# A change to a kernel

A Trainium2 kernel in raw Bass. Each change is traced through the code before it is run; then its result is given, and at the end why.

## The inputs

From the reference program:

~~~python
D_MODEL = 1024
BATCH = 1
SEQ = 1024
DEPTH = 1
DEC_BATCH = 8
DEC_SEQ = 8
PAST_LEN = 8192
PAGE_SIZE = 128
D_MIX = D_MODEL
A_WIDTH = D_MIX // 2
B_WIDTH = D_MIX - A_WIDTH
A_HEADS = 4
A_HEAD_DIM = A_WIDTH // A_HEADS
CHUNK = 128
B_GROUPS = 4
B_GROUP_DIM = B_WIDTH // B_GROUPS
POOL_WINDOWS = (2, 4, 8, 16)
POOL_STATE = max(POOL_WINDOWS) - 1
N_EXPERT_GROUPS = 4
EXPERTS_PER_GROUP = 8
N_EXPERTS = N_EXPERT_GROUPS * EXPERTS_PER_GROUP
TOP_K = 2
D_EXPERT = D_MODEL // 2
MOE_BLOCK = 128
EPS = 1e-6
kernel_name = "hymba_gmlp_pool_hmoe_step"
_drawn_inputs = setup_inputs
def setup_inputs(seed: int = 0) -> dict:
    key = jax.random.key(seed)
    ks = jax.random.split(key, 24)
    f = jnp.float32
    nrm = lambda k, shape, s: jax.random.normal(k, shape, f) * s
    return {
        "x_prompt": nrm(ks[0], (BATCH, SEQ, D_MODEL), 1.0),
        "x_sample": nrm(ks[1], (DEC_BATCH, DEC_SEQ, D_MODEL), 1.0),
        "state_pool": nrm(ks[2], (DEPTH, DEC_BATCH, POOL_STATE, B_WIDTH), 1.0),
        "norm1_g": 1.0 + nrm(ks[3], (DEPTH, D_MODEL), 0.02),
        "w_in": nrm(ks[4], (DEPTH, D_MODEL, 2 * A_WIDTH + B_WIDTH), D_MODEL ** -0.5),
        "a_norm_g": 1.0 + nrm(ks[5], (DEPTH, A_WIDTH), 0.02),
        "a_norm_b": nrm(ks[6], (DEPTH, A_WIDTH), 0.02),
        "a_ws": nrm(ks[7], (DEPTH, A_HEADS, CHUNK, CHUNK), 0.5 * CHUNK ** -0.5),
        "a_bs": 1.0 + nrm(ks[8], (DEPTH, A_HEADS, CHUNK), 0.1),
        "b_w": nrm(ks[9], (DEPTH, B_GROUPS, B_GROUP_DIM, B_GROUP_DIM), B_GROUP_DIM ** -0.5),
        "b_scale": 1.0 + nrm(ks[10], (DEPTH, B_WIDTH), 0.1),
        "w_out": nrm(ks[11], (DEPTH, D_MIX, D_MODEL), D_MIX ** -0.5),
        "norm2_g": 1.0 + nrm(ks[12], (DEPTH, D_MODEL), 0.02),
        "r1_w": nrm(ks[13], (DEPTH, D_MODEL, N_EXPERT_GROUPS), D_MODEL ** -0.5),
        "r1_b": nrm(ks[14], (DEPTH, N_EXPERT_GROUPS), 0.01),
        "r2_w": nrm(ks[15], (DEPTH, N_EXPERT_GROUPS, D_MODEL, EXPERTS_PER_GROUP), D_MODEL ** -0.5),
        "r2_b": nrm(ks[16], (DEPTH, N_EXPERT_GROUPS, EXPERTS_PER_GROUP), 0.01),
        "exp_w1": nrm(ks[17], (DEPTH, N_EXPERTS, D_MODEL, D_EXPERT), D_MODEL ** -0.5),
        "exp_w3": nrm(ks[18], (DEPTH, N_EXPERTS, D_MODEL, D_EXPERT), D_MODEL ** -0.5),
        "exp_w2": nrm(ks[19], (DEPTH, N_EXPERTS, D_EXPERT, D_MODEL), D_EXPERT ** -0.5),
        "normf_g": 1.0 + nrm(ks[20], (D_MODEL,), 0.02),
    }
def setup_inputs(seed=0):
    import zlib
    import numpy as np
    out = dict(_drawn_inputs(seed))
    spreads = {}
    factors = {'a_norm_g': 21.225,
     'a_norm_b': 21.122,
     'r1_b': 10.583,
     'normf_g': 25.609,
     'r2_b': 7.808,
     'norm2_g': 2.796}
    for name, (base, spread) in spreads.items():
        noise = np.random.default_rng([zlib.crc32(name.encode()), seed]).standard_normal(out[name].shape)
        drawn = base * np.exp(spread * noise) if base else spread * noise
        out[name] = __import__('jax').numpy.asarray(drawn.astype(out[name].dtype))
    for name, factor in factors.items():
        out[name] = (out[name] * factor).astype(out[name].dtype)
    return out
~~~

## The kernel

This version passes the check below. Parts that the changes do not touch are left out, as marked.

~~~python
from contextlib import ExitStack
import concourse.bass as bass
from concourse import mybir
P = 128
D = 1024
SEQ = 1024
NS = 64
DEC, DSEQ = 8, 8
T = SEQ + NS
NT = SEQ // P + 1
KD = D // P
AW = 512
HEADS = GROUPS = 4
STATE = 15
WINDOWS = (2, 4, 8, 16)
TAIL = 32
NG, NE, EPG = 4, 32, 8
NR = NG + NE
# ... lines 19 to 28 stand in the diff
NEWTON = -1.0 / (2 * 4 * 1024)
BIG = 1.0e30
NOWHERE = 1 << 14
LASTSLOT = NE * (REG - P) + NE - 1
F32 = mybir.dt.float32
I32 = mybir.dt.int32
# ... lines 35 to 37 left out
AX = mybir.AxisListType.X
def reached(eng, sem, n):
    if not isinstance(n, int) or n > 0:
        eng.wait_ge(sem, n)
def not_first(h, s=0):
    return not (isinstance(h, int) and h == 0) or s > 0
def build(nc, x_prompt, x_sample, state_pool, norm1_g, w_in, a_norm_g, a_norm_b, ws_sht, bs_th,
# ... lines 45 to 48 left out
    with ctx:
        def sb(name, shape, dt=F32):
            return ctx.enter_context(nc.sbuf_tensor(name, shape, dt))
        def sem(name):
            return ctx.enter_context(nc.semaphore(name))
# ... lines 54 to 57 left out
        xres = sb("xres", [P, NT, D])
# ... lines 59 to 62 left out
        ident = sb("ident", [P, P])
# ... lines 64 to 68 left out
        state = sb("state", [P, AW])
# ... lines 70 to 76 left out
        g2t = sb("g2t", [P, KD])
# ... lines 78 to 84 left out
        crow = sb("crow", [P, NG + NE + MAXO + OVER])
        ids = sb("ids", [P, NT, 2, 2], I32)
        base = sb("base", [P, NE])
# ... lines 88 to 99 left out
        junk = sb("junk", [P, D])
        ss1 = sb("ss1", [P, 4])
        ss2 = sb("ss2", [P, 4])
        ssf = sb("ssf", [P, 4, NT])
        lnst = sb("lnst", [P, 16])
        logits = sb("logits", [P, NR])
        ra = sb("ra", [P, 3 * NG])
        rv = sb("rv", [P, 8])
        rm = sb("rm", [P, NE])
        oh = [sb(f"oh{c}", [P, NE]) for c in range(2)]
        mk = sb("mk", [P, NE])
        rs = sb("rs", [P, NE])
        rd = sb("rd", [P, NT, NG])
        vd = sb("vd", [P, NT])
# ... lines 114 to 124 stand in the diff
        gslot = [sb(f"gslot{s}", [P, 1]) for s in range(2)]
        xg = [sb(f"xg{s}", [P, D]) for s in range(2)]
        oidx = sb("oidx", [P, 2], I32)
        xT = hT
        s1 = u
        hh = v
        hhT = poolT
        s1T = u[:, 0:KF * CAP].rearrange("p (j n) -> p j n", n=CAP)
        ys = [xn, xn2]
        x3 = [big[:, j * D:(j + 1) * D] for j in range(NT)]
        filler = xg[0][:, 0:NE * REG * 2 // P].bitcast(I32)
        ps = ctx.enter_context(nc.psum_tensor("ps", [P, 8, 512], F32))
        wide = ps[:, 0:2, :].rearrange("p a (k n) -> p (a k) n", n=P)
        up1 = ps[:, 2, 0:KF * CAP].rearrange("p (j n) -> p j n", n=CAP)
        up3 = ps[:, 3, 0:KF * CAP].rearrange("p (j n) -> p j n", n=CAP)
# ... lines 140 to 150 left out
        x2_stored = sem("x2_stored")
# ... lines 152 to 192 left out
        filled = sem("filled")
        wst_masked = sem("wst_masked")
        p7_stored = sem("p7_stored")
        outs = sem("outs")
# ... lines 197 to 202 stand in the diff
        rank_taken = sem("rank_taken")
        dest_ready = sem("dest_ready")
        table_stored = sem("table_stored")
        gate_exp = sem("gate_exp")
        gate_step = sem("gate_step")
        plan_step = sem("plan_step")
        plan_ready = sem("plan_ready")
        tabs_in = sem("tabs_in")
        chunk_in = [sem(f"chunk_in{c}") for c in range(2 * CH)]
        used = sem("used")
        gidx_ready = sem("gidx_ready")
        sidx_ready = sem("sidx_ready")
        pidx_ready = sem("pidx_ready")
        gate_in = [sem(f"gate_in{s}") for s in range(2)]
        rows_in = [sem(f"rows_in{s}") for s in range(2)]
        rows_out = [sem(f"rows_out{s}") for s in range(2)]
        xgT_done = sem("xgT_done")
        xgT_ready = sem("xgT_ready")
        silu_done = sem("silu_done")
        hhT_ready = sem("hhT_ready")
        y_ready = sem("y_ready")
# ... lines 224 to 238 left out
        x3_in = [sem(f"x3_in{j}") for j in range(NT)]
# ... lines 240 to 242 left out
        rs3 = sem("rs3")
        rs3_step = sem("rs3_step")
        y_out = sem("y_out")
        LAST = NT - 1
# ... lines 247 to 252 stand in the diff
            with eng.Fori(2, LAST - 1) as i:
                step(i, "mid", "mid", "mid", "mid")
            step(LAST - 1, "mid", "mid", "mid", "sample")
            step(LAST, "sample", "mid", "mid", None)
# ... lines 257 to 260 left out
        def _(sp):
# ... lines 262 to 268 left out
            def chunk_src(e, c):
                half = c % 2
                if c < 4:
                    w = (exp_w1, exp_w3)[c // 2]
                    return w[0, e].rearrange("(p k) n -> p (k n)", k=KD)[:, half * CHW:(half + 1) * CHW]
                return exp_w2[0, e, half * 2 * P:(half + 1) * 2 * P, :].rearrange("(k p) n -> p k n", p=P)
            def chunk_dst(n, c):
                return chunk[n] if c < 4 else chunk[n].rearrange("p (k n) -> p k n", k=2)
            sp.dma_start(xres[:, 0, :], xp[0:P, :]).then_inc(in_x0, 16)
            sp.dma_start(ident[:, :], c_ident).then_inc(in_first, 16)
            sp.dma_start(g1t[:, :], norm1_g[0].rearrange("(p k) -> p k", k=KD)).then_inc(in_first, 16)
# ... lines 280 to 289 left out
            sp.dma_start(xres[:, 1, :], xp[P:2 * P, :]).then_inc(in_x1, 16)
# ... lines 291 to 304 left out
            load_late(state[0:DEC * STATE, :], state_pool[0].rearrange("b s c -> (b s) c"))
# ... lines 306 to 311 left out
            sp.dma_start(xres[:, 2:NT - 1, :],
                         xp[2 * P:SEQ, :].rearrange("(j p) d -> p j d", p=P)).then_inc(in_x, 16)
            sp.dma_start(xres[0:NS, NT - 1, :], x_sample.rearrange("b s d -> (b s) d")).then_inc(in_x, 16)
            sp.dma_start(pool_s[0, :, 0:STATE - DSEQ, :],
                         state_pool[0, :, DSEQ:STATE, :]).then_inc(state_moved, 16)
            sp.wait_ge(filler_step, 3)
            sp.dma_start(slot_table.rearrange("(p q) c -> p (q c)", p=P), filler).then_inc(in_filler, 16)
# ... lines 319 to 325 stand in the diff
                             xres[0:m, i, :]).then_inc(x2_stored, 16)
                reached(sp, x2n_ready, i + 1)
                sp.dma_start(h2_rows[bass.ts(i, P), :] if m == P else h2_rows[SEQ:T, :],
                             xn2[0:m, :]).then_inc(h2_stored, 16)
            with sp.Fori(0, LAST - 1) as i:
# ... lines 331 to 334 left out
            sp.wait_ge(p_copied, NT)
            for b in range(DEC):
                sp.dma_start(pool_s[0, b, STATE - DSEQ:STATE, :],
                             p[b * DSEQ:(b + 1) * DSEQ, :]).then_inc(outs, 16)
            sp.wait_ge(v_ready, NT)
# ... lines 340 to 357 stand in the diff
            sp.wait_ge(gate_step, 4)
            sp.dma_start(gate_rows.rearrange("(p c) o -> p (c o)", p=P),
                         gates.rearrange("p j c -> p (j c)")).then_inc(gates_stored, 16)
            for s in range(2):
# ... lines 362 to 368 stand in the diff
            over = sp.value_load(plan[0:1, 2 * MAXO:2 * MAXO + 1], min_val=0, max_val=MAXO)
            with sp.If(over > 0):
                with sp.Fori(0, over) as g:
                    e = sp.value_load(plan[0:1, bass.ds(g, 1)], min_val=0, max_val=NE - 1)
                    sp.wait_ge(ov_free, g + 1)
                    for c in range(CH):
                        sp.dma_start(chunk_dst(c, c), chunk_src(e, c)).then_inc(ov_w, 16)
            for s in range(2):
                sp.wait_ge(rows_out[s], 16 * (NE // 2))
            sp.wait_ge(state_moved, 16)
            sp.wait_ge(ov_free, over + 1)
            for j in range(NT):
                m = P if j < LAST else NS
                sp.dma_start(x3[j][0:m, :], x3_rows[P * j:P * j + m, :]).then_inc(x3_in[j], 16)
            for j in range(NT):
# ... lines 384 to 387 left out
            sp.wait_ge(y_stored, 16 * NT)
        @block.gpsimd
        def _(pool):
            pool.memset(wst_s[:, :, :], 0.0).then_inc(zeroed, 1)
            pool.iota(filler.rearrange("p (q c) -> p q c", c=2), pattern=[[1, NE * REG // P], [0, 2]], base=0,
                      channel_multiplier=NE * REG // P).then_inc(filled, 1)
            pool.memset(xg[1][:, :], 0.0).then_inc(filled, 1)
            pool.memset(ones[:, :], 1.0).then_inc(filled, 1)
            pool.memset(rd[:, :, :], 0.0).then_inc(filled, 1)
# ... lines 397 to 402 stand in the diff
                    pool.wait_ge(in_late, 16 * len(late))
                pool.affine_select(out=w[0:m, :, :], in_=w[0:m, :, :], compare_op=ALU.is_ge, fill=0.0,
                                   base=0, pattern=[[0, HEADS], [1, m]], channel_multiplier=-1)\
                    .then_inc(wst_masked, 1)
            pool.iota(ids[:, :, :, 1], pattern=[[2, NT], [1, 2]], base=0, channel_multiplier=2 * NT)\
# ... lines 408 to 410 left out
            for j in range(NT):
                m = P if j < LAST else NS
                pool.wait_ge(dest_ready, j + 1)
                for c in range(2):
                    pool.indirect_dma_start(
                        slot_table, bass.IndirectOffsetOnAxis(ap=dest[0:m, j, c:c + 1], axis=0),
                        ids[0:m, j, c, :], None, bounds_check=NE * REG - 1, oob_is_err=False)\
                        .then_inc(table_stored, 16)
            pool.memset(xg[0][:, :], 0.0).then_inc(filled, 1)
            pool.wait_ge(filled, 8)
            pool.wait_ge(h2_stored, 16 * NT)
            last_token, last_pair, last_row = pool.to_reg(T - 1), pool.to_reg(2 * NT * P - 1), pool.to_reg(T + P - 1)
            def gather(dst, idx, done):
                pool.indirect_dma_start(
                    dst, None, h2_rows, bass.IndirectOffsetOnAxis(ap=idx.bitcast(U32), axis=0),
                    bounds_check=last_token, oob_is_err=False).then_inc(done, 16)
            def gather_gate(dst, idx, done):
                pool.indirect_dma_start(
                    dst, None, gate_rows, bass.IndirectOffsetOnAxis(ap=idx.bitcast(U32), axis=0),
                    bounds_check=last_pair, oob_is_err=False).then_inc(done, 16)
            def scatter_add(src, idx, done):
# ... lines 432 to 474 stand in the diff
            over = pool.value_load(plan[0:1, 2 * MAXO:2 * MAXO + 1], min_val=0, max_val=MAXO)
            pool.memset(oidx[:, :], 0).then_inc(ov_free, 1)
            with pool.If(over > 0):
                with pool.Fori(0, over) as g:
                    row = pool.value_load(plan[0:1, bass.ds(g + MAXO, 1)], min_val=0, max_val=LASTSLOT)
                    turn = pool.to_reg(16 * g + 16)
                    pool.wait_ge(ov_free, g + 1)
                    pool.dma_start(oidx[:, :], slot_table[bass.ds(row, P, NE), :]).then_inc(ov_idx, 16)
                    pool.wait_ge(filled, 8)
                    pool.wait_ge(ov_idx, turn)
                    gather(xg[0][:, :], oidx[:, 0:1], ov_rows)
                    pool.wait_ge(filled, 8)
                    pool.wait_ge(ov_idx, turn)
                    gather_gate(gslot[0][:, :], oidx[:, 1:2], ov_gate)
# ... lines 489 to 493 left out
                    pool.wait_ge(ov_rows, turn)
                    pool.wait_ge(ov_out, turn)
                    pool.memset(gidx[0][:, :], 0).then_inc(ov_free, 1)
        @block.scalar
        def _(act):
# ... lines 499 to 504 left out
            def square1(i, m, x):
                reached(act, rs1, i)
                act.activation(junk[0:m, :], x, ACT.Square, accum_out=ss1[0:m, 0:1]).then_inc(sq1, 1)
            def step(i, cur, prev, pprev, nxt):
# ... lines 509 to 521 left out
                if cur:
# ... lines 523 to 533 left out
                    take(p, 4, cur, ACT.Copy).then_inc(p_copied, 1)
                    act.wait_ge(pooled, i + 1)
                    act.activation(poolT[:, :, 0:m],
                                   ps[:, 6, :].rearrange("p (g n) -> p g n", n=P)[:, :, 0:m],
                                   ACT.Copy).then_inc(poolT_ready, 1)
                    act.wait_ge(yaT_done, i + 1)
                    act.activation(yT[:, 0:HEADS, 0:m],
                                   ps[:, 5, :].rearrange("p (k n) -> p k n", n=P)[:, :, 0:m],
                                   ACT.Copy).then_inc(yaT_ready, 1)
            act.wait_ge(in_x0, 16)
            square1(0, P, xres[:, 0, :])
            pipeline(act, step)
# ... lines 546 to 565 stand in the diff
                    act.wait_ge(ov_up, 2 * g + 1)
                    act.activation(s1[:, :], ps[:, 2, :], ACT.Silu).then_inc(ov_silu, 1)
                    act.wait_ge(ov_down, g + 1)
                    act.wait_ge(ov_gate, 16 * g + 16)
                    act.activation(ys[0][:, :], ps[:, 5:7, :].rearrange("p a n -> p (a n)"), ACT.Copy,
                                   scale=gslot[0][:, 0:1]).then_inc(ov_y, 1)
            for j in range(NT):
# ... lines 573 to 577 left out
                act.activation(junk[0:m, :], x3[j][0:m, :], ACT.Square,
                               accum_out=ssf[0:m, 0, j:j + 1]).then_inc(sq3, 1)
        @block.vector
        def _(dve):
            def run(chain, step, turn, done):
                for n, op in enumerate(chain[:-1]):
                    op().then_inc(step, 1)
                    dve.wait_ge(step, (len(chain) - 1) * turn + n + 1)
                chain[-1]().then_inc(done, 1)
# ... lines 587 to 597 left out
            def norm1(i, m, x):
# ... lines 599 to 602 left out
                dve.tensor_scalar(xn[0:m, :], x, ss1[0:m, 1:2], NEWTON, ALU.mult, ALU.mult).then_inc(xn_ready, 1)
# ... lines 604 to 609 left out
            def choose(i, m):
# ... lines 611 to 615 left out
                chain = [lambda: dve.tensor_tensor(logits[0:m, :], ps[0:m, 2, 0:NR], rb[0:m, :], ALU.add),
# ... lines 617 to 637 left out
            def place(i, m):
# ... lines 639 to 642 left out
                dve.scalar_tensor_tensor(base[:, :], ps[:, 5, NE:2 * NE], float(NE), base[:, :], ALU.mult, ALU.add)\
                    .then_inc(rank_taken, 1)
# ... lines 645 to 650 left out
                last.then_inc(r2_step, 1)
                dve.wait_ge(r2_step, 4 * i + 4)
                dve.tensor_copy(dest[0:m, i, :], destf[0:m, :]).then_inc(dest_ready, 1)
            def step(i, cur, prev, pprev, nxt):
# ... lines 655 to 659 left out
                if prev:
                    m = m_of(prev)
                    dve.wait_ge(out_a, i)
                    dve.tensor_tensor(xres[0:m, i - 1, 0:512], xres[0:m, i - 1, 0:512], ps[0:m, 6, :],
                                      ALU.add).then_inc(x2a_ready, 1)
                    dve.wait_ge(out_b, i)
                    dve.tensor_tensor(xres[0:m, i - 1, 512:D], xres[0:m, i - 1, 512:D],
                                      ps[NS:P, 7, :] if prev == "sample" else ps[0:m, 7, :],
                                      ALU.add).then_inc(x2_ready, 1)
# ... lines 669 to 680 left out
                if cur:
# ... lines 682 to 692 left out
                    dve.tensor_scalar(v[0:m, :], vg[0:m, :], lnst[0:m, 6:7], lnst[0:m, 9:10],
                                      ALU.subtract, ALU.mult).then_inc(ln_step, 1)
# ... lines 695 to 698 left out
                    dve.tensor_tensor(v[0:m, :], v[0:m, :], ab[0:m, :], ALU.add).then_inc(v_ready, 1)
                if cur:
# ... lines 701 to 705 left out
                    for h in range(HEADS):
                        c = slice(h * P, (h + 1) * P)
                        last = dve.scalar_tensor_tensor(ya[0:m, c], ps[0:m, 5, c], bias[0:m, h:h + 1],
                                                        u[0:m, c], ALU.add, ALU.mult)
                    last.then_inc(ya_ready, 1)
# ... lines 711 to 722 left out
                if prev:
# ... lines 724 to 726 left out
                    dve.tensor_tensor(h2T[:, :, 0:m], wide[:, :, 0:m],
                                      g2t[:, :].unsqueeze(2).to_broadcast([P, KD, m]), ALU.mult)\
# ... lines 729 to 732 left out
            norm1(0, P, xres[:, 0, :])
            dve.wait_ge(filled, 1)
            dve.tensor_scalar(filler, filler, 5, P - 1, ALU.logical_shift_right, ALU.bitwise_and).then_inc(filler_step, 1)
            tok, pair = filler.rearrange("p (q c) -> p c q", c=2)[:, 0, :], filler.rearrange("p (q c) -> p c q", c=2)[:, 1, :]
            dve.wait_ge(filler_step, 1)
            dve.tensor_scalar(tok, tok, float(T), None, ALU.add).then_inc(filler_step, 1)
            dve.tensor_scalar(pair, pair, float(NOWHERE), None, ALU.add).then_inc(filler_step, 1)
            dve.wait_ge(in_first, 32)
# ... lines 741 to 746 stand in the diff
                 lambda: dve.scalar_tensor_tensor(g0, vd[:, :], 1.0, g0, ALU.add, ALU.mult),
# ... lines 748 to 798 stand in the diff
                with dve.Fori(0, over) as g:
                    dve.wait_ge(ov_xT, g + 1)
                    dve.tensor_tensor(xT[:, :, :], wide, g2t[:, :].unsqueeze(2).to_broadcast([P, KD, P]),
                                      ALU.mult).then_inc(ov_x, 1)
                    dve.wait_ge(ov_silu, g + 1)
                    dve.wait_ge(ov_up, 2 * g + 2)
                    dve.tensor_tensor(hh[:, :], s1[:, :], ps[:, 3, :], ALU.mult).then_inc(ov_hh, 1)
                    dve.wait_ge(ov_hT, g + 1)
                    dve.tensor_copy(hhT[:, :, :], ps[:, 4, :].rearrange("p (k n) -> p k n", n=P))\
                        .then_inc(ov_h, 1)
            def norm_tiles(turn, tiles):
                dve.wait_ge(sq3, tiles[-1] + 1)
                w = ssf[:, :, tiles[0]:tiles[-1] + 1]
                rstd(w, w[:, 0:1], 1.0 / D, rs3_step, turn, rs3, several=True)
                dve.wait_ge(rs3, turn + 1)
                for j in tiles:
                    m = P if j < LAST else NS
                    dve.scalar_tensor_tensor(x3[j][0:m, :], x3[j][0:m, :], ssf[0:m, 1, j:j + 1],
                                             gf[0:m, :], ALU.mult, ALU.mult).then_inc(y_out, 1)
            dve.memset(ssf[:, :, :], 1.0).then_inc(ssf_set, 1)
            dve.tensor_scalar(gf[:, :], gf[:, :], NEWTON, None, ALU.mult).then_inc(ssf_set, 1)
# ... lines 820 to 823 left out
        def _(pe):
            def turn(x, m, done, k=KD, bank=0):
                xs = x[0:m, :].rearrange("t (p k) -> t k p", k=k)
                for c in range(k):
                    last = pe.transpose(ps[:, bank + c // 4, (c % 4) * P:(c % 4) * P + m], xs[:, c, :],
                                        ident[0:m, 0:m])
                last.then_inc(done, 1)
            def half_tile_projections(i):
                w = AW // 2
                for bank, part, free, done in ((2, 1, v_gelu, proj_v), (3, 0, u_gelu, proj_u), (4, 2, p_copied, proj_p)):
# ... lines 834 to 836 left out
                    for k in range(KD):
                        for c in range(2):
                            last = pe.matmul(ps[c * NS:(c + 1) * NS, bank, c * w:(c + 1) * w], hT[:, k, 0:NS],
                                             win[:, k, part * AW + c * w:part * AW + (c + 1) * w],
                                             start=(k == 0), stop=(k == KD - 1), skip_group_check=True)
                    last.then_inc(done, 1)
            def half_tile_output(ks):
                for k in ks:
                    for c, done in ((0, out_a), (1, out_b)):
                        last = pe.matmul(ps[c * NS:(c + 1) * NS, 6 + c, :], yT[:, k, 0:NS],
                                         wout[:, k, c * 512:(c + 1) * 512],
                                         start=(k == 0), stop=(k == KD - 1), skip_group_check=True)
                        if k == KD - 1:
                            last.then_inc(done, 1)
            def step(i, cur, prev, pprev, nxt):
# ... lines 852 to 860 left out
                if cur:
# ... lines 862 to 865 left out
                    for bank, part, free, done in () if cur == "sample" else \
# ... lines 867 to 875 left out
                        last.then_inc(done, 1)
                    w = wst_s if cur == "sample" else wst
                    pe.wait_ge(v_ready, i + 1)
                    if pprev:
                        pe.wait_ge(rank_taken, i - 1)
# ... lines 881 to 886 left out
                    last.then_inc(z_done, 1)
# ... lines 888 to 893 left out
                    for g in range(GROUPS):
                        for n, (src, bnd, kk) in enumerate(parts):
                            for c in range(P // w):
                                last = pe.matmul(ps[c * w:(c + 1) * w, 6, g * P:g * P + m],
                                                 src[0:kk, g * P + c * w:g * P + (c + 1) * w], bnd[0:kk, g, 0:m],
                                                 start=(n == 0), stop=(n == len(parts) - 1), skip_group_check=True)
                    last.then_inc(pooled, 1)
# ... lines 901 to 904 left out
                if cur:
# ... lines 906 to 910 left out
                    for g in range(GROUPS):
                        for c in range(P // w):
                            last = pe.matmul(ps[c * w:(c + 1) * w, 6, g * P:g * P + m], bw[:, g, c * w:(c + 1) * w],
                                             poolT[:, g, 0:m], start=True, stop=True, skip_group_check=True)
                    last.then_inc(yb_done, 1)
# ... lines 916 to 920 left out
                if cur:
# ... lines 922 to 928 left out
                    else:
                        for k in range(KD):
                            last = pe.matmul(ps[0:m, 6, :], yT[:, k, 0:m], wout[:, k, 0:512],
                                             start=(k == 0), stop=(k == KD - 1))
                        last.then_inc(out_a, 1)
                if prev:
                    pe.wait_ge(h2T_ready, i)
                    w = P // SPLIT
                    for k in range(KD):
                        for c in range(m_of(prev) // w):
                            last = pe.matmul(ps[c * w:(c + 1) * w, 2, 0:NR], h2T[:, k, c * w:(c + 1) * w], rw[:, k, :],
                                             start=(k == 0), stop=(k == KD - 1), skip_group_check=True)
                    last.then_inc(logit_done, 1)
                if cur == "sample":
                    half_tile_output(range(2, KD))
                elif cur:
                    m = m_of(cur)
                    for k in range(KD):
                        last = pe.matmul(ps[0:m, 7, :], yT[:, k, 0:m], wout[:, k, 512:D],
                                         start=(k == 0), stop=(k == KD - 1))
                    last.then_inc(out_b, 1)
            pe.wait_ge(in_first, 32)
            pe.wait_ge(xn_ready, 1)
            turn(xn, P, xT_done)
            pipeline(pe, step)
            def up_weights(n):
# ... lines 955 to 962 stand in the diff
                        pe.wait_ge(hhT_ready, b)
                    for part, out in enumerate((up1, up3)):
                        for half in range(2):
                            n = CH * s + 2 * part + half
                            pe.wait_ge(chunk_in[n], 16 * h + 16)
                            for k in range(4):
# ... lines 969 to 982 stand in the diff
                    for half in range(2):
                        n = CH * s + 4 + half
# ... lines 985 to 1000 stand in the diff
                with pe.Fori(0, over) as g:
                    pe.wait_ge(ov_rows, 16 * g + 16)
                    turn(xg[0], P, ov_xT)
                    pe.wait_ge(ov_x, g + 1)
                    pe.wait_ge(ov_w, 16 * CH * g + 16 * CH)
                    for m in range(2):
                        for k in range(KD):
                            last = pe.matmul(ps[:, 2 + m, :], xT[:, k, :], up_weights(2 * m + k // 4)[:, k % 4, :],
                                             start=(k == 0), stop=(k == KD - 1))
                        last.then_inc(ov_up, 1)
                    pe.wait_ge(ov_hh, g + 1)
                    for k in range(KF):
                        last = pe.transpose(ps[:, 4, k * P:(k + 1) * P], hh[:, k * P:(k + 1) * P], ident[:, :])
                    last.then_inc(ov_hT, 1)
                    pe.wait_ge(ov_h, g + 1)
                    for cols in range(2):
                        for k in range(KF):
                            last = pe.matmul(ps[:, 5 + cols, :], hhT[:, k, :],
                                             down_weights(4 + k // 2)[:, k % 2, cols * 512:(cols + 1) * 512],
                                             start=(k == 0), stop=(k == KF - 1))
                    last.then_inc(ov_down, 1)
def constants():
# ... lines 1023 to 1027 left out
    own = -(d == 0).astype(f)
# ... lines 1029 to 1037 left out
    ds = (STATE + r[None, :] - sr[:, None])[:, None, :]
# ... lines 1039 to 1049 left out
def kernel(**inputs):
# ... lines 1051 to 1063 left out
    order = ["x_prompt", "x_sample", "state_pool", "norm1_g", "w_in", "a_norm_g", "a_norm_b", "ws_sht", "bs_th",
# ... lines 1065 to 1079 left out
~~~

## The check

Each version is built for the chip and then run in the instruction-level simulator with its race detector on. The run must end, and the outputs must be finite and agree with the reference within bounds. A version can fail by a data race, a semaphore race, a deadlock, NaN or inf, wrong values, a read of memory that it has not written, or a refusal by the build. The simulator fills memory that was never written with NaN and refuses most reads of bytes that still belong to an earlier tile.

## Change 1, to the kernel above

~~~diff
--- before.py
+++ after.py
@@ -19,10 +19,13 @@
 FE = 512
 KF = FE // P
 REG = -(-T // P) * P
-OVER = 8
-MAXO = 24
+OVER = 9
+MAXO = 36
 CAP = 96
 SPLIT = 2
+FIRST = NE - 2
+CLASSES = ((1, 4, (96, 56)), (4, 7, (88, 64)), (7, 10, (84, 64)), (10, 13, (80, 68)), (13, 16, (76, 72)))
+SMALL = max(c[1] for _, _, c in CLASSES)
 CH = 6
 CHW = 2048
 EPS = 1e-6
@@ -114,11 +117,18 @@
         gates = sb("gates", [P, NT, 2])
         destf = sb("destf", [P, 2])
         dest = sb("dest", [P, NT, 2], U32)
-        cmp = junk[0:1, 0:MAXO * NE].rearrange("p (n e) -> p n e", e=NE)
+        flat = xres.rearrange("p j d -> p (j d)")
+        cmp = flat[0:1, 0:MAXO * NE].rearrange("p (n e) -> p n e", e=NE)
+        picked = flat[0:1, MAXO * NE:2 * MAXO * NE].rearrange("p (n e) -> p n e", e=NE)
         blk = sb("blk", [1, 4, NE])
-        planf = sb("planf", [1, 2 * MAXO + 1])
-        plan = sb("plan", [1, 2 * MAXO + 1], I32)
+        planf = state[0:1, 5 * NE:5 * NE + 2 * MAXO + 1]
+        plan = state[0:1, 5 * NE + 2 * MAXO + 1:5 * NE + 2 * (2 * MAXO + 1)].bitcast(I32)
         tabs = sb("tabs", [P, NE, 2], I32)
+        caps = sb("caps", [1, NE])
+        key_own = sb("key_own", [P, 4])
+        key_row = state[0:1, 0:3 * NE].rearrange("p (a e) -> p a e", e=NE)
+        key_int = state[0:1, 3 * NE:5 * NE].bitcast(I32).rearrange("p (a e) -> p a e", e=NE)
+        order = key_int[:, 1, :]
         gidx = [sb(f"gidx{s}", [P, 1], I32) for s in range(2)]
         sidx = [sb(f"sidx{s}", [P, 1], I32) for s in range(2)]
         pidx = [sb(f"pidx{s}", [P, 1], I32) for s in range(2)]
@@ -197,6 +207,11 @@
         r1_step = sem("r1_step")
         mk_ready = sem("mk_ready")
         base_set = sem("base_set")
+        caps_set = sem("caps_set")
+        sort_step = sem("sort_step")
+        onehot_ready = sem("onehot_ready")
+        keys_done = sem("keys_done")
+        order_ready = sem("order_ready")
         pairs_numbered = sem("pairs_numbered")
         rank_done = sem("rank_done")
         r2_step = sem("r2_step")
@@ -247,6 +262,18 @@
         small, late = [], []
         def m_of(kind):
             return NS if kind == "sample" else P
+        def places(h):
+            return h - 1, h * -1 + (NE - 2)
+        def pairs(eng, block_pair):
+            block_pair(0, (CAP, CAP))
+            for lo, hi, caps_of in CLASSES:
+                if hi < NE // 2:
+                    with eng.Fori(lo, hi) as h:
+                        block_pair(h, caps_of)
+                else:
+                    with eng.Fori(lo, hi - 1) as h:
+                        block_pair(h, caps_of)
+                    block_pair(hi - 1, caps_of, last=True)
         def pipeline(eng, step):
             step(0, "first", None, None, "mid")
             step(1, "mid", "mid", None, "mid")
@@ -319,7 +346,7 @@
             sp.wait_ge(filled, 4)
             sp.dma_start(x3_rows[T:T + P, :], xg[1][:, :]).then_inc(trash_zeroed, 16)
             for n in range(10, 2 * CH):
-                sp.dma_start(chunk_dst(n, n - CH), chunk_src(1, n - CH)).then_inc(chunk_in[n], 16)
+                sp.dma_start(chunk_dst(n, n - CH), chunk_src(FIRST + 1, n - CH)).then_inc(chunk_in[n], 16)
             def store_h2(i, m=P):
                 reached(sp, x2_ready, i + 1)
                 sp.dma_start(x3_rows[bass.ts(i, P), :] if m == P else x3_rows[SEQ:T, :],
@@ -340,18 +367,19 @@
             sp.dma_start(v_s[0].rearrange("b s c -> (b s) c"), v[0:NS, :]).then_inc(outs, 16)
             sp.wait_ge(proj_p, NT)
             for n in range(CH):
-                sp.dma_start(chunk_dst(n, n), chunk_src(0, n)).then_inc(chunk_in[n], 16)
+                sp.dma_start(chunk_dst(n, n), chunk_src(FIRST, n)).then_inc(chunk_in[n], 16)
             store_h2(LAST, NS)
             sp.wait_ge(outs, 16 * (DEC + 1))
             def load_chunk(e, n):
                 sp.dma_start(chunk_dst(n, n % CH), chunk_src(e, n % CH)).then_inc(chunk_in[n], 16)
             def load_weights(h):
+                turn = [sp.value_load(order[0:1, bass.ds(at, 1)], min_val=0, max_val=NE - 1) for at in places(h)]
                 for n in range(2 * CH):
                     s, c = n // CH, n % CH
                     before = sp.to_reg(CH * (2 * h + s - 2) + c + 1)
                     sp.wait_ge(out_b, NT)
                     sp.wait_ge(used, before)
-                    load_chunk(2 * h + s, n)
+                    load_chunk(turn[s], n)
             sp.wait_ge(table_stored, 16 * 2 * NT)
             sp.dma_start(tabs.rearrange("p e c -> p (e c)")[0:CAP, :],
                          slot_table.rearrange("(r e) c -> r (e c)", e=NE)[0:CAP, :]).then_inc(tabs_in, 16)
@@ -362,7 +390,8 @@
                 sp.wait_ge(rows_in[s], 16)
             sp.wait_ge(out_b, NT)
             for n in range(CH, 10):
-                load_chunk(1, n)
+                load_chunk(FIRST + 1, n)
+            sp.wait_ge(order_ready, 1)
             with sp.Fori(1, NE // 2) as h:
                 load_weights(h)
             sp.wait_ge(plan_ready, 1)
@@ -397,6 +426,10 @@
             pool.memset(vd[:, :], 0.0).then_inc(filled, 1)
             for s in range(2):
                 pool.memset(gslot[s][:, :], 0.0).then_inc(filled, 1)
+            pool.memset(caps[:, FIRST:NE], float(NE * CAP)).then_inc(caps_set, 1)
+            for lo, hi, (big_cap, small_cap) in CLASSES:
+                pool.memset(caps[:, lo - 1:hi - 1], float(NE * big_cap)).then_inc(caps_set, 1)
+                pool.memset(caps[:, NE - 1 - hi:NE - 1 - lo], float(NE * small_cap)).then_inc(caps_set, 1)
             pool.wait_ge(in_small, 16 * len(small))
             for w, m in ((wst, P), (wst_s, NS)):
                 if w is wst_s:
@@ -432,43 +465,48 @@
                 pool.indirect_dma_start(
                     x3_rows, bass.IndirectOffsetOnAxis(ap=idx.bitcast(U32), axis=0), src, None,
                     bounds_check=last_row, oob_is_err=True, compute_op=ALU.add).then_inc(done, 16)
-            def fetch(b, s):
-                pool.tensor_copy(gidx[s][0:CAP, :], tabs[0:CAP, b, 0:1]).then_inc(gidx_ready, 1)
+            def expert_at(at):
+                return pool.value_load(order[0:1, bass.ds(at, 1)], min_val=0, max_val=NE - 1)
+            def entries(e, m, c):
+                return tabs[0:m, e, c:c + 1] if isinstance(e, int) else \
+                    tabs[0:m, bass.ds(e, 1), c].rearrange("p e -> p e")
+            def fetch(b, s, e, m):
+                pool.tensor_copy(gidx[s][0:m, :], entries(e, m, 0)).then_inc(gidx_ready, 1)
                 count = pool.to_reg(b + 1) if not isinstance(b, int) else b + 1
                 pool.wait_ge(filled, 8)
                 pool.wait_ge(gidx_ready, count)
-                gather(xg[s][0:CAP, :], gidx[s][0:CAP, :], rows_in[s])
-            def block_pair(h, last=False):
-                for s in range(2):
+                gather(xg[s][0:m, :], gidx[s][0:m, :], rows_in[s])
+            def block_pair(h, caps_of, last=False):
+                now = (FIRST, FIRST + 1) if not not_first(h) else [expert_at(at) for at in places(h)]
+                after = [expert_at(at) for at in places(h + 1)] if not last else None
+                for s, m in enumerate(caps_of):
                     b = 2 * h + s
                     if not last:
                         pool.wait_ge(xgT_done, b + 1)
                         pool.wait_ge(rows_in[s], 16 * h + 16)
-                        fetch(b + 2, s)
+                        fetch(b + 2, s, after[s], SMALL if s else m)
                     if not_first(h):
                         pool.wait_ge(rows_out[s], 16 * h)
                         pool.wait_ge(gate_in[s], 16 * h)
                     count = b + 1 if isinstance(b, int) else pool.to_reg(b + 1)
-                    pool.tensor_copy(pidx[s][0:CAP, :], tabs[0:CAP, b, 1:2]).then_inc(pidx_ready, 1)
-                    pool.tensor_copy(sidx[s][0:CAP, :], tabs[0:CAP, b, 0:1]).then_inc(sidx_ready, 1)
+                    pool.tensor_copy(pidx[s][0:m, :], entries(now[s], m, 1)).then_inc(pidx_ready, 1)
+                    pool.tensor_copy(sidx[s][0:m, :], entries(now[s], m, 0)).then_inc(sidx_ready, 1)
                     pool.wait_ge(gates_stored, 16)
                     pool.wait_ge(pidx_ready, count)
-                    gather_gate(gslot[s][0:CAP, :], pidx[s][0:CAP, :], gate_in[s])
+                    gather_gate(gslot[s][0:m, :], pidx[s][0:m, :], gate_in[s])
                     pool.wait_ge(table_stored, 16 * 2 * NT)
                     if not_first(h, s):
                         pool.wait_ge(rows_out[1 - s], 16 * h + (16 if s else 0))
                     pool.wait_ge(sidx_ready, count)
                     pool.wait_ge(y_ready, count)
-                    scatter_add(ys[s][0:CAP, :], sidx[s][0:CAP, :], rows_out[s])
+                    scatter_add(ys[s][0:m, :], sidx[s][0:m, :], rows_out[s])
             pool.wait_ge(tabs_in, 16)
             for s in range(2):
-                fetch(s, s)
+                fetch(s, s, FIRST + s, CAP)
             pool.wait_ge(trash_zeroed, 16)
             pool.wait_ge(x2_stored, 16 * NT)
-            block_pair(0)
-            with pool.Fori(1, NE // 2 - 1) as h:
-                block_pair(h)
-            block_pair(NE // 2 - 1, last=True)
+            pool.wait_ge(order_ready, 1)
+            pairs(pool, block_pair)
             for s in range(2):
                 pool.wait_ge(rows_out[s], 16 * (NE // 2))
             pool.wait_ge(plan_ready, 1)
@@ -546,20 +584,18 @@
             act.wait_ge(dest_ready, NT)
             act.activation(rd[:, :, :], rd[:, :, :], ACT.Exp).then_inc(gate_exp, 1)
             act.activation(vd[:, :], vd[:, :], ACT.Exp).then_inc(gate_exp, 1)
-            def block_pair(h):
-                for s in range(2):
+            def block_pair(h, caps_of, last=False):
+                for s, m in enumerate(caps_of):
                     b = 2 * h + s
                     act.wait_ge(used, CH * b + 2)
-                    act.activation(s1T, up1, ACT.Silu).then_inc(silu_done, 1)
+                    act.activation(s1T[:, :, 0:m], up1[:, :, 0:m], ACT.Silu).then_inc(silu_done, 1)
                     act.wait_ge(used, CH * b + CH)
                     if not_first(h):
                         act.wait_ge(rows_out[s], 16 * h)
                     act.wait_ge(gate_in[s], 16 * h + 16)
-                    act.activation(ys[s][0:CAP, :], ps[0:CAP, 5:7, :].rearrange("p a n -> p (a n)"), ACT.Copy,
-                                   scale=gslot[s][0:CAP, 0:1]).then_inc(y_ready, 1)
-            block_pair(0)
-            with act.Fori(1, NE // 2) as h:
-                block_pair(h)
+                    act.activation(ys[s][0:m, :], ps[0:m, 5:7, :].rearrange("p a n -> p (a n)"), ACT.Copy,
+                                   scale=gslot[s][0:m, 0:1]).then_inc(y_ready, 1)
+            pairs(act, block_pair)
             over = act.value_load(plan[0:1, 2 * MAXO:2 * MAXO + 1], min_val=0, max_val=MAXO)
             with act.If(over > 0):
                 with act.Fori(0, over) as g:
@@ -741,6 +777,25 @@
             take_hT(0, P)
             dve.wait_ge(filled, 7)
             pipeline(dve, step)
+            key, beaten, back = key_own[0:FIRST, 0:1], key_own[0:FIRST, 1:2], key_own[0:FIRST, 2:3]
+            keyed, above, onehot = rs[0:FIRST, :], rm[0:FIRST, 0:FIRST], oh[0][0:FIRST, :]
+            dve.wait_ge(rank_taken, NT)
+            dve.wait_ge(dest_ready, NT)
+            run([lambda: dve.tensor_tensor(keyed, base[0:FIRST, :], ident[0:FIRST, 0:NE], ALU.mult),
+                 lambda: dve.tensor_reduce(key, keyed, AX, ALU.add),
+                 lambda: dve.tensor_scalar(above, base[0:FIRST, 0:FIRST], key, None, ALU.is_gt),
+                 lambda: dve.tensor_reduce(beaten, above, AX, ALU.add),
+                 lambda: dve.tensor_scalar(back, beaten, -1.0, float(NE), ALU.mult, ALU.add),
+                 lambda: dve.tensor_scalar(onehot, crow[0:FIRST, NG:NR], back, None, ALU.is_equal)],
+                sort_step, 0, onehot_ready)
+            keys, experts = key_row[:, 0, :], key_row[:, 1, :]
+            dve.wait_ge(keys_done, 1)
+            dve.tensor_copy(keys[:, 0:FIRST], ps[0:1, 4, 0:FIRST]).then_inc(sort_step, 1)
+            dve.tensor_copy(keys[:, FIRST:NE], base[0:1, FIRST:NE]).then_inc(sort_step, 1)
+            dve.wait_ge(sort_step, 7)
+            dve.tensor_copy(key_int[:, 0, :], keys).then_inc(sort_step, 1)
+            dve.wait_ge(sort_step, 8)
+            dve.tensor_scalar(order, key_int[:, 0, :], NE - 1, None, ALU.bitwise_and).then_inc(order_ready, 1)
             dve.wait_ge(gate_exp, 2)
             g0, g1 = gates[:, :, 0], gates[:, :, 1]
             run([lambda: dve.tensor_reduce(g0, rd[:, :, :], AX, ALU.add),
@@ -748,51 +803,60 @@
                  lambda: dve.reciprocal(g0, g0),
                  lambda: dve.tensor_tensor(g1, g0, vd[:, :], ALU.mult),
                  ], gate_step, 0, gate_step)
-            def take_xgT(b):
+            own, end, one = blk[:, 0, :], blk[:, 1, :], blk[:, 2, :]
+            begin, ahead = blk[:, 3, :], key_row[:, 2, :]
+            numbers, thresholds = crow[0:1, NR:NR + MAXO], blk[:, 2, 0:OVER]
+            over_k = junk[0:1, 512:512 + NE * OVER].rearrange("p (e k) -> p e k", k=OVER)
+            by_n = lambda x: x.unsqueeze(1).to_broadcast([1, MAXO, NE])
+            def plan_overflow():
+                dve.wait_ge(caps_set, 1 + 2 * len(CLASSES))
+                dve.wait_ge(x2_stored, 16 * NT)
+                dve.wait_ge(order_ready, 1)
+                run([lambda: dve.tensor_copy(experts, order),
+                     lambda: dve.tensor_tensor(begin, experts, caps[:, :], ALU.add),
+                     lambda: dve.tensor_tensor(keys, keys, begin, ALU.subtract),
+                     lambda: dve.memset(ahead, 0.0),
+                     lambda: dve.tensor_tensor(ahead[:, 0:NE - 1], begin[:, 1:NE], begin[:, 0:NE - 1], ALU.subtract),
+                     lambda: dve.tensor_scalar(thresholds, crow[0:1, NR + MAXO:], float(P), float(NE),
+                                               ALU.subtract, ALU.mult),
+                     lambda: dve.tensor_tensor(over_k, keys.unsqueeze(2).to_broadcast([1, NE, OVER]),
+                                               thresholds.unsqueeze(1).to_broadcast([1, NE, OVER]), ALU.is_gt),
+                     lambda: dve.tensor_reduce(own, over_k, AX, ALU.add),
+                     lambda: dve.memset(one, 1.0),
+                     lambda: dve.tensor_tensor_scan(end, one, own, 0.0, ALU.mult, ALU.add),
+                     lambda: dve.tensor_tensor(cmp, by_n(end), numbers.unsqueeze(2).to_broadcast([1, MAXO, NE]),
+                                               ALU.is_le),
+                     lambda: dve.tensor_tensor(picked, cmp, by_n(ahead), ALU.mult),
+                     lambda: dve.tensor_reduce(planf[:, 0:MAXO], picked, AX, ALU.add),
+                     lambda: dve.tensor_scalar(planf[:, 0:MAXO], planf[:, 0:MAXO], begin[:, 0:1], None, ALU.add),
+                     lambda: dve.tensor_tensor(cmp, cmp, by_n(end), ALU.mult),
+                     lambda: dve.tensor_reduce(planf[:, MAXO:2 * MAXO], cmp, AX, ALU.max),
+                     lambda: dve.tensor_tensor(planf[:, MAXO:2 * MAXO], numbers, planf[:, MAXO:2 * MAXO],
+                                               ALU.subtract),
+                     lambda: dve.scalar_tensor_tensor(planf[:, MAXO:2 * MAXO], planf[:, MAXO:2 * MAXO], float(P * NE),
+                                                      planf[:, 0:MAXO], ALU.mult, ALU.add),
+                     lambda: dve.tensor_scalar(planf[:, MAXO:2 * MAXO], planf[:, MAXO:2 * MAXO],
+                                               float(LASTSLOT), None, ALU.min),
+                     lambda: dve.tensor_copy(planf[:, 2 * MAXO:], end[:, NE - 1:NE]),
+                     lambda: dve.tensor_copy(plan[:, :], planf[:, :]),
+                     lambda: dve.tensor_scalar(plan[:, 0:MAXO], plan[:, 0:MAXO], NE - 1, None, ALU.bitwise_and)],
+                    plan_step, 0, plan_ready)
+            def take_xgT(b, m):
                 dve.wait_ge(xgT_done, b + 1)
-                dve.tensor_tensor(xT[:, :, 0:CAP], wide[:, :, 0:CAP], g2t[:, :].unsqueeze(2).to_broadcast([P, KD, CAP]),
+                dve.tensor_tensor(xT[:, :, 0:m], wide[:, :, 0:m], g2t[:, :].unsqueeze(2).to_broadcast([P, KD, m]),
                                   ALU.mult).then_inc(xgT_ready, 1)
-            def block_pair(h, last=False):
-                for s in range(2):
+            def block_pair(h, caps_of, last=False):
+                for s, m in enumerate(caps_of):
                     b = 2 * h + s
                     dve.wait_ge(silu_done, b + 1)
                     dve.wait_ge(used, CH * b + 4)
-                    dve.tensor_tensor(hhT[:, :, 0:CAP], s1T, up3, ALU.mult).then_inc(hhT_ready, 1)
+                    dve.tensor_tensor(hhT[:, :, 0:m], s1T[:, :, 0:m], up3[:, :, 0:m], ALU.mult).then_inc(hhT_ready, 1)
                     if not (last and s):
-                        take_xgT(b + 1)
-            take_xgT(0)
-            own, end, one = blk[:, 0, :], blk[:, 1, :], blk[:, 2, :]
-            numbers, thresholds = crow[0:1, NR:NR + MAXO], blk[:, 2, 0:OVER]
-            over_k = junk[0:1, 512:512 + NE * OVER].rearrange("p (e k) -> p e k", k=OVER)
-            by_n = lambda x: x.unsqueeze(1).to_broadcast([1, MAXO, NE])
-            run([lambda: dve.scalar_tensor_tensor(blk[:, 3, :], base[0:1, :], -float(NE), crow[0:1, NG:NR],
-                                                  ALU.add, ALU.add),
-                 lambda: dve.tensor_scalar(thresholds, crow[0:1, NR + MAXO:], float(P - CAP), float(NE),
-                                           ALU.subtract, ALU.mult),
-                 lambda: dve.tensor_tensor(over_k, blk[:, 3, :].unsqueeze(2).to_broadcast([1, NE, OVER]),
-                                           thresholds.unsqueeze(1).to_broadcast([1, NE, OVER]), ALU.is_gt),
-                 lambda: dve.tensor_reduce(own, over_k, AX, ALU.add),
-                 lambda: dve.memset(one, 1.0),
-                 lambda: dve.tensor_tensor_scan(end, one, own, 0.0, ALU.mult, ALU.add),
-                 lambda: dve.tensor_tensor(cmp, by_n(end), numbers.unsqueeze(2).to_broadcast([1, MAXO, NE]),
-                                           ALU.is_le),
-                 lambda: dve.tensor_reduce(planf[:, 0:MAXO], cmp, AX, ALU.add),
-                 lambda: dve.tensor_scalar(planf[:, 0:MAXO], planf[:, 0:MAXO], float(NE - 1), None, ALU.min),
-                 lambda: dve.tensor_tensor(cmp, cmp, by_n(end), ALU.mult),
-                 lambda: dve.tensor_reduce(planf[:, MAXO:2 * MAXO], cmp, AX, ALU.max),
-                 lambda: dve.tensor_tensor(planf[:, MAXO:2 * MAXO], numbers, planf[:, MAXO:2 * MAXO], ALU.subtract),
-                 lambda: dve.tensor_scalar(planf[:, MAXO:2 * MAXO], planf[:, MAXO:2 * MAXO], CAP / P, float(P * NE),
-                                           ALU.add, ALU.mult),
-                 lambda: dve.tensor_tensor(planf[:, MAXO:2 * MAXO], planf[:, 0:MAXO], planf[:, MAXO:2 * MAXO],
-                                           ALU.add),
-                 lambda: dve.tensor_scalar(planf[:, MAXO:2 * MAXO], planf[:, MAXO:2 * MAXO],
-                                           float(LASTSLOT), None, ALU.min),
-                 lambda: dve.tensor_copy(planf[:, 2 * MAXO:], end[:, NE - 1:NE]),
-                 lambda: dve.tensor_copy(plan[:, :], planf[:, :])], plan_step, 0, plan_ready)
-            block_pair(0)
-            with dve.Fori(1, NE // 2 - 1) as h:
-                block_pair(h)
-            block_pair(NE // 2 - 1, last=True)
+                        take_xgT(b + 1, caps_of[1 - s])
+                    if not not_first(h, s):
+                        plan_overflow()
+            take_xgT(0, CAP)
+            pairs(dve, block_pair)
             dve.wait_ge(plan_ready, 1)
             over = dve.value_load(plan[0:1, 2 * MAXO:2 * MAXO + 1], min_val=0, max_val=MAXO)
             with dve.If(over > 0):
@@ -955,8 +1019,8 @@
                 return chunk[n].rearrange("p (k n) -> p k n", n=FE)
             def down_weights(n):
                 return chunk[n].rearrange("p (k n) -> p k n", n=D)
-            def block_pair(h, last_pair=False):
-                for s in range(2):
+            def block_pair(h, caps_of, last=False):
+                for s, m in enumerate(caps_of):
                     b = 2 * h + s
                     pe.wait_ge(xgT_ready, b + 1)
                     if not_first(h, s):
@@ -969,14 +1033,14 @@
                                 for j in range(KF):
                                     for c in range(SPLIT):
                                         w = P // SPLIT
-                                        last = pe.matmul(out[c * w:(c + 1) * w, j, :],
+                                        last = pe.matmul(out[c * w:(c + 1) * w, j, 0:m],
                                                          up_weights(n)[:, k, j * P + c * w:j * P + (c + 1) * w],
-                                                         xT[:, 4 * half + k, 0:CAP], start=(half + k + j == 0),
+                                                         xT[:, 4 * half + k, 0:m], start=(half + k + j == 0),
                                                          stop=(half + k == 4), skip_group_check=True)
                             last.then_inc(used, 1)
-                    if not (last_pair and s):
+                    if not (last and s):
                         pe.wait_ge(rows_in[1 - s], 16 * h + (32 if s else 16))
-                        turn(xg[1 - s], CAP, xgT_done)
+                        turn(xg[1 - s], max(caps_of[1 - s], SMALL), xgT_done)
                     if not_first(h, s):
                         pe.wait_ge(y_ready, b)
                     pe.wait_ge(hhT_ready, b + 1)
@@ -985,16 +1049,16 @@
                         pe.wait_ge(chunk_in[n], 16 * h + 16)
                         for k in range(2):
                             for cols in range(2):
-                                last = pe.matmul(ps[0:CAP, 5 + cols, :], hhT[:, 2 * half + k, 0:CAP],
+                                last = pe.matmul(ps[0:m, 5 + cols, :], hhT[:, 2 * half + k, 0:m],
                                                  down_weights(n)[:, k, cols * 512:(cols + 1) * 512],
                                                  start=(half + k == 0), stop=(half + k == 2))
                         last.then_inc(used, 1)
+            pe.wait_ge(onehot_ready, 1)
+            pe.matmul(ps[0:1, 4, 0:NE], key_own[0:FIRST, 0:1], oh[0][0:FIRST, :], start=True, stop=True)\
+                .then_inc(keys_done, 1)
             pe.wait_ge(rows_in[0], 16)
             turn(xg[0], CAP, xgT_done)
-            block_pair(0)
-            with pe.Fori(1, NE // 2 - 1) as h:
-                block_pair(h)
-            block_pair(NE // 2 - 1, last_pair=True)
+            pairs(pe, block_pair)
             pe.wait_ge(plan_ready, 1)
             over = pe.value_load(plan[0:1, 2 * MAXO:2 * MAXO + 1], min_val=0, max_val=MAXO)
             with pe.If(over > 0):
~~~

### Trace

1. Hunks in order.
- Constants: OVER 9, MAXO 36, FIRST 30, CLASSES, SMALL = 72.
- Buffers: `cmp` moves into `xres`, and `picked` is a new view there. `planf` and `plan` move into `state` row 0, where `key_row` and `key_int` are new views. `caps` and `key_own` are new.
- Semaphores: caps_set, sort_step, onehot_ready, keys_done, order_ready.
- Helpers: `places` and `pairs`.
- sp: first weights come from experts 30 and 31, later ones from `order`.
- pool: `caps` memsets, `entries`, dynamic expert indices, per-class row counts.
- act: per-class m.
- dve: a sort before the gates, and a rewritten plan after block 0.
- pe: a key matmul into bank 4 and per-class m.

2. Layout. `key_row` is state columns 0:96, `key_int` 96:160, with `order` at 128:160. `planf` is 160:233 and `plan` 233:306. All are disjoint and below 512. `cmp` is flat 0:1152 and `picked` 1152:2304, inside 9216. `over_k` ends at 512 + 32*9 = 800 of 1024. `crow` grows by 13 floats and `caps`/`key_own` are small, while two old tensors disappear, so space does not grow materially.

3. What does `base` hold? The old plan computed base - NE + crow[NG:NR] and compared it with NE*(CAP + 128k). The new one-hot compares crow with back = 32 - beaten. The contents of crow are left out. Both uses agree with crow = 32 - e and base = 32*count + e. The keys are then distinct, key & 31 is e, and the largest, 32*1088 + 31 = 34847, is exact in the vector engine's fp32.

4. Sort. Diagonal: base[p, :] * ident row p, summed, gives key p. `above` counts larger keys, and beaten = rank 0..29. The one-hot puts 1 at column rank. The matmul key_own.T @ onehot, K = 30, M = 1, N = 32, yields the sorted keys; columns 30 and 31 are replaced from base. The five inner increments leave sort_step 5, the two copies 7, then 8. Waits 7 and 8 match, and each dependent step has a wait, including same-engine read-after-write.

5. Could the key matmul hit a bank 4 still being read by ScalarE's copy of p? In the last step act issues the p copy with p_copied, then the poolT copy with poolT_ready. The wait before PE's `bw` matmul is in left-out lines. Its operand poolT comes from that act copy, and ScalarE is a strict FIFO, so the bank is most likely quiet. DVE reaches onehot_ready only after its own pipeline. The next bank 4 write is the overflow path, behind plan_ready, which follows DVE's read.

6. Are writes to `state` row 0 safe against PE's pooling reads? DVE writes after keys_done. The Trainium skill's TensorE page says matmuls start and complete in program order, so every pooling matmul is finished by then. `pool_s` is moved from DRAM `state_pool`, not from this tile.

7. Are writes to `xres` row 0 safe? `dve.wait_ge(x2_stored, 16 * NT)` closes the DMA readers. DVE's own uses are earlier. ScalarE's second-norm read feeds a DVE statistic ahead of h2. The h2 DMA reads xn2, not xres. Chunk placement is left out, yet the waits on proj_p and out_b fit win and wout (48 KiB is six 8 KiB chunks, 32 KiB is four), leaving xres unaliased.

8. caps. Increments: 1 + 5*2 = 11, wait 11. Class (1,4): caps[0:3] = 96*32, caps[27:30] = 56*32. places(1) = 0, 29; places(3) = 2, 27. Class (13,16): caps[12:15] and caps[15:18]; places(15) = 14, 15. Every position 0..31 is written before the read.

9. Plan. keys - begin = 32*(count - cap), tested above 128k*32: the right block count. Even a bound that ignores the sort, 1088 - 56 = 1032, needs no more than nine. With j experts finished, planf = begin[0] + telescoped `ahead` = begin[j], and ahead[31] is set to 0. The start is begin + 4096*k. `& 31` leaves the expert. The LASTSLOT clamp matters only for a cap above 0 with k = 8, needing over 1080 tokens on one expert; unlikely for this data. Chain waits use turn 0 and a fresh plan_step. `one` overwrites `thresholds` only after `over_k` is formed.

10. Loops. Pairs run 0, 1-3, 4-6, 7-9, 10-12, 13-14, then 15 with last=True. At hi = 16 the branch runs Fori(13,15), then block_pair(15). That is sixteen pairs, and rows_out reaches 16*16, as awaited.

11. Fetched rows against used rows.
- h=0: both slots hold 96. PE turns xg[1] at max(96,72) = 96, DVE takes 96. Pool fetches block 2 with 96 rows and block 3 with 72.
- h=3 to 4: slot 0 fetched 96, turned 96, taken 96, used 88. Slot 1 fetched 72, turned 72, taken 64, used 64.
- h=14 to 15: slot 0 fetched 76, used 76; slot 1 fetched 72, used 72.
No consumer reads past its producer. Rows whose filler index is out of bounds keep finite older data and scatter to trash rows.

12. PSUM. `out[..., j, 0:m]` keeps stride 96. The first matmul of each half clears that bank's bits for its quadrants, and the other j columns then overwrite and accumulate. act and dve read only 0:m. The down matmul writes 0:m of banks 5 and 6, and act reads 0:m.

13. Could the engines deadlock? Pool waits order_ready before pair 0; that needs DVE's pipeline and PE's key matmul, neither of which needs pool's later work. act supplies gate_exp independently. plan_overflow waits on x2_stored and caps_set, both independent of block 1. sp's weight loop waits order_ready, long set by then. `used` counts stay six per block.

14. Are the dynamic operands usable? `order[0:1, bass.ds(at, 1)]` resembles the existing load from plan. `tabs[0:m, bass.ds(e,1), c]` gives [m,1]. `h * -1 + 30` runs from 29 down to 15. Five loops with four value loads each on pool raise register use; the Trainium skill does not state the register budget, so this remains a build risk without printed evidence.

15. Correspondence. sp loads turn[s] from places(h), and pool uses the same places for `now` and for `after` one pair later, with pair 0 as 30 and 31 everywhere. chunk_in counts stay one per pair for each n: n = 0..5, 6..9 and 10..11 load once up front.

16. Weighing: no certain fault appears. The riskiest access is the reuse of `xres` row 0 for `cmp`, closed by `dve.wait_ge(x2_stored, 16 * NT)`. Next are bank 4 and the register use. The forecast is a pass.

Verdict before the run: it passes the check (chance of passing: 77 in 100).

### Result

The version deadlocked.

~~~text
DeadlockException: Deadlock detected!
simulate(): machine quiescent with 7 timeline(s) still parked — deadlock:
  Core 0: PE waits for DVE, DVE waits for PE.
  The program has branches, so an instruction said to be still to come may never run.
  Core 0: PE is stuck at I-4075 (EventSemaphore, just before kernel.py:1036): xgT_ready (Sem202) is 2 and must be >= 3. DVE I-2861 (TensorTensor, kernel.py:846) would add 1, but DVE is stuck at it; 11 more instructions would add to it.
  Core 0: DVE is stuck at I-2861 (TensorTensor, kernel.py:846): xgT_done (Sem201) is 2 and must be >= 3. PE I-4220 (Matmult, kernel.py:892) would add 1, but comes 137 instructions after I-4075, where PE is stuck; 5 more instructions would add to it.
  Core 0: PL is stuck at I-6078 (FusedRegOps, just before kernel.py:474): xgT_done (Sem201) is 2 and must be >= 3. PE I-4220 (Matmult, kernel.py:892) would add 1, but comes 137 instructions after I-4075, where PE is stuck; 5 more instructions would add to it.
  Core 0: SP is stuck at I-6052 (FusedRegOps, just before kernel.py:374): used (Sem191) is 12 and must be >= 13. PE I-4112 (Matmult, kernel.py:1036) would add 1, but comes 33 instructions after I-4075, where PE is stuck; 71 more instructions would add to it.
  Core 0: ACT is stuck at I-1646 (Activation, kernel.py:591): used (Sem191) is 12 and must be >= 14. PE I-4112 (Matmult, kernel.py:1036) would add 1, but comes 33 instructions after I-4075, where PE is stuck; 71 more instructions would add to it.
~~~

## Trying a fix

PE at I-4075 opens block 2 and needs `xgT_ready` 3; DVE, in `take_xgT(2)`, needs `xgT_done` 3. The count is 2: one from the `turn` before `pairs`, one from block 0. Block 1 owes the third. The change renamed PE's parameter `last_pair` to `last`, but the same body assigns `last = pe.matmul(...)` before it tests `if not (last and s)`. A matmul object is true, so the turn survives at s = 0 and is skipped at s = 1 in every pair. PL, SP and ACT wait behind it. A repair must keep the flag apart from the instruction. Restoring `last_pair` in PE, with `pairs` passing True by position, leaves every matmul line alone. The printed pool, act and dve bodies of `block_pair` never assign `last`.

~~~diff
--- before.py
+++ after.py
@@ -274,5 +274,5 @@
                     with eng.Fori(lo, hi - 1) as h:
                         block_pair(h, caps_of)
-                    block_pair(hi - 1, caps_of, last=True)
+                    block_pair(hi - 1, caps_of, True)
         def pipeline(eng, step):
             step(0, "first", None, None, "mid")
@@ -1020,5 +1020,5 @@
             def down_weights(n):
                 return chunk[n].rearrange("p (k n) -> p k n", n=D)
-            def block_pair(h, caps_of, last=False):
+            def block_pair(h, caps_of, last_pair=False):
                 for s, m in enumerate(caps_of):
                     b = 2 * h + s
@@ -1039,5 +1039,5 @@
                                                          stop=(half + k == 4), skip_group_check=True)
                             last.then_inc(used, 1)
-                    if not (last and s):
+                    if not (last_pair and s):
                         pe.wait_ge(rows_in[1 - s], 16 * h + (32 if s else 16))
                         turn(xg[1 - s], max(caps_of[1 - s], SMALL), xgT_done)
~~~

Block 1 now turns `xg[0]` and brings `xgT_done` to 3. Over sixteen pairs PE makes 1 + 31 = 32 turns, one for each `take_xgT`, and only block 31 skips its turn. All four bodies take the third argument by position. No buffer or semaphore is added. The remaining risk lies in what the deadlock hid: the pairs with smaller caps, the blocks of the experts read from `order`, and the use of the overflow plan. Their counts and row ranges agree in the printed code, so a pass is likely. Chance of passing: 86 in 100.

The patched version passed the check.

The run bears out that the patch cures the fault: PE's missing turns are back, no order is added, and nothing of the change is given up. The check accepted all three edits together; the patched version was not run on a chip. The smaller caps and the sorted experts ran under the check, but the result does not show whether the overflow branch was entered. No other printed body of `block_pair` needs mending.

## Why change 1 failed

The deciding rule is Python name binding, seen in the code: a parameter is an ordinary local name, and an assignment in the body replaces its value for every later test. PE's guard decides at build time whether the `rows_in` wait and the transposes are emitted. The missing turns are therefore absent from the program itself, and a chip would wait forever too (not run).

Before the change the flag was called `last_pair` and only the instruction was called `last`, so the two never met.

The trace in hindsight. Step 13 went wrong. It declared no deadlock from order_ready, x2_stored and `used`, and never counted `xgT_done` on PE. Step 10 counts the sixteen pairs correctly, but it did not ask whether `last` can be true in any other pair on PE, and its "rows_out reaches 16*16" does not come true in the failing version. Step 16's "no certain fault appears" is false for the same reason. Step 11 stated rows "turned" in both slots without checking that the guarded `turn` is emitted at s = 1: for h = 3 to 4, slot 0's "turned 96" has no instruction behind it until the patched version.

The printed code showed it: the signature renames `last_pair` to `last`, while `last.then_inc(used, 1)` stands just above `if not (last and s)`. A hand run of PE through pair 0 would have set its increments of `xgT_done` against DVE's next wait. Step 1 reduced the PE hunks to "a key matmul into bank 4 and per-class m" and dropped the rename.

Step 13's line that `used` counts stay six per block is right for what a block emits, but in the failing version PE never gets past its first wait in block 2.

To carry over. When a change renames a parameter of a Python function that builds instructions, or adds an assignment to its name, check every assignment to that name that can run before a test of it. In a loop, that includes an assignment below the test, made in an earlier iteration. Then count increments of the guarded semaphore for the first pair on both engines.
